# A change to a kernel

A Trainium2 kernel in Tile. Each change is traced through the code before it is run; then its result is given, and at the end why.

## The inputs

From the reference program:

~~~python
D_MODEL = 1024
BATCH = 1
SEQ = 256
DEPTH = 2
N_EVEN = (DEPTH + 1) // 2
N_ODD = DEPTH // 2
GLA_HEADS = 4
GLA_DK = 64
GLA_DV = 128
GLA_GATE_RANK = 16
GLA_GATE_TAU = 16.0
GLA_CHUNK = 64
DSA_HEADS = 4
DSA_HEAD_DIM = 128
IDX_HEADS = 8
IDX_DIM = 64
DSA_TOPK = 256
POOL_WINDOWS = (2, 4, 8, 16)
POOL_GROUPS = 4
POOL_CH = 128
SB_HEADS = 4
SB_HEAD_DIM = 128
BLOCK_Q = 128
ROPE_THETA = 10000.0
NORM_EPS = 1e-6
D_FF = ((8 * D_MODEL + 3 * 256 - 1) // (3 * 256)) * 256
AB_SPLITS = (GLA_HEADS * GLA_DK, GLA_HEADS * GLA_DK, GLA_HEADS * GLA_DV, GLA_GATE_RANK,
             GLA_HEADS * GLA_DV,
             DSA_HEADS * DSA_HEAD_DIM, DSA_HEADS * DSA_HEAD_DIM, DSA_HEADS * DSA_HEAD_DIM,
             IDX_HEADS * IDX_DIM, IDX_DIM, IDX_HEADS)
AB_IN = sum(AB_SPLITS)
D_MIX_AB = GLA_HEADS * GLA_DV + DSA_HEADS * DSA_HEAD_DIM
CD_SPLITS = (POOL_GROUPS * POOL_CH, SB_HEADS * SB_HEAD_DIM, SB_HEADS * SB_HEAD_DIM,
             SB_HEADS * SB_HEAD_DIM)
def setup_inputs(seed=0):
    out = dict(first_inputs(seed))
    for name, value in second_inputs(seed + 1).items():
        if name != "x":
            out[name + "_2"] = value
    return out
def setup_inputs(seed=0):
    import zlib
    import numpy as np
    out = dict(_drawn_inputs(seed))
    spreads = {}
    factors = {'gla_gate_b': 8.0,
     'dsa_q_norm': 5.413,
     'dsa_k_norm': 6.76,
     'sb_q_norm': 5.036,
     'sb_k_norm': 4.875,
     'lambda_q1_2': 6.035,
     'lambda_k1_2': 5.227,
     'lambda_q2_2': 2.91,
     'attn_subln_g_2': 4.968,
     'ffn_norm_g_2': 4.506,
     'final_norm_g_2': 2.716}
    for name, (base, spread) in spreads.items():
        noise = np.random.default_rng([zlib.crc32(name.encode()), seed]).standard_normal(out[name].shape)
        drawn = base * np.exp(spread * noise) if base else spread * noise
        out[name] = __import__('jax').numpy.asarray(drawn.astype(out[name].dtype))
    for name, factor in factors.items():
        out[name] = (out[name] * factor).astype(out[name].dtype)
    return out
~~~

## The kernel

This version passes the check below. Parts that the changes do not touch are left out, as marked.

~~~python
from contextlib import ExitStack
import numpy as np
import concourse.bass as bass
import concourse.tile as tile
from concourse import mybir
from concourse._compat import with_exitstack
F32 = mybir.dt.float32
F32R = mybir.dt.float32r
I32 = mybir.dt.int32
AF = mybir.ActivationFunctionType
ALU = mybir.AluOpType
AX = mybir.AxisListType
PSUM = bass.MemoryType.PSUM
P = 128
D = 1024
KD = 8
S = 256
DFF = 2816
KF = DFF // P
NEXP = 16
CAP = 34
NM = 16
L2 = S + NM
EPS = 1e-6
NEG = -1e30
TAKEN = -2e30
def _constants():
# ... lines 28 to 31 left out
    parts = {}
# ... lines 33 to 35 left out
    parts["ge"] = (i >= j)
    parts["ones"] = np.ones((P, P))
    parts["gb"] = (same & (i <= j)) / 16.0
    parts["gm"] = same * ((i <= j).astype(np.float64) - (i <= mid)) / 16.0
    parts["gl"] = (same & (i > j)) / 16.0
    parts["sel4"] = np.repeat(((r % 32) == 0)[:, None], P, axis=1)
    rot = np.zeros((P, P))
    for m in range(P):
        if m % 64 < 32:
            rot[m + 32, m] = -1.0
        else:
            rot[m - 32, m] = 1.0
    parts["rot"] = rot
    inv = (10000.0 ** (-(np.arange(64) / 64.0))).astype(np.float32)
    parts["invf"] = np.repeat(inv[None, :], P, axis=0)
    parts["iota1"] = np.repeat(np.arange(1, CAP + 1)[None, :], P, axis=0)
    offs, arrs = {}, []
    for which, names in enumerate((("ident", "lt", "ones", "rot", "iota1"),
                                   ("sel4", "ge", "gt", "gb", "gm", "gl", "invf"))):
        at = 0
        for n in names:
            offs[n] = (which, at, parts[n].shape[1])
            at += parts[n].shape[1]
        arrs.append(np.concatenate([np.asarray(parts[n], np.float32) for n in names], axis=1))
    inv2 = (10000.0 ** (-(np.arange(0, 64, 2) / 64.0))).astype(np.float32)
# ... lines 61 to 72 left out
        np.concatenate([band0, band1], axis=2).reshape(P, 4 * 384))
CONST, COFF, ROPE2, BAND = _constants()
VCOLS = {"c": (0, 8), "mn0": (8, 8), "fn0": (16, 8), "mn1": (24, 8), "fn1": (32, 8), "mn2": (40, 8),
         "pscale": (48, 4), "sbq": (52, 1), "sbk": (53, 1), "conv": (54, 12), "ab0": (66, 48), "ab1": (114, 48), "fn2": (162, 8)}
NVC = 170
ROWS = {"out_norm": (0, 128), "dq": (128, 128), "dk": (256, 128), "subln": (384, 128), "ffn2": (512, 1024),
        "final": (1536, 1024), "g00": (2560, 1024), "g10": (3584, 1024), "g01": (4608, 1024), "g11": (5632, 1024),
        "lam": (6656, 256)}
NROW = 6912
def _pack(v):
    a = {k: np.asarray(x) for k, x in v.items()}
    def cols(x):
        return x.reshape(-1, P).T
    def wchunks(w, n):
        k = w.shape[0] // P
        return w.reshape(k, P, w.shape[1] // n, n).transpose(2, 1, 0, 3)
# ... lines 89 to 91 left out
    vec = [cols(a["c"][0]), cols(a["mix_norm"][0]), cols(a["ffn_norm"][0]), cols(a["mix_norm"][1]),
           cols(a["ffn_norm"][1]), cols(a["mix_norm_g_2"][0]), cols(a["pool_scale"][0]), cols(a["sb_q_norm"][0]),
           cols(a["sb_k_norm"][0]), cols(a["conv_w_2"][0].reshape(-1)), cols(a["ada_b"][0]), cols(a["ada_b"][1]),
           cols(a["ffn_norm_g_2"][0])]
    out["vec"] = np.concatenate(vec, axis=1)
    rows = [a["gla_out_norm"][0], a["dsa_q_norm"][0], a["dsa_k_norm"][0], a["attn_subln_g_2"][0], a["ffn_norm_g_2"][0],
            a["final_norm_g_2"], a["ada_b"][0, 2048:3072], a["ada_b"][0, 5120:6144], a["ada_b"][1, 2048:3072],
            a["ada_b"][1, 5120:6144], a["lambda_q1_2"][0], a["lambda_k1_2"][0], a["lambda_q2_2"][0],
            a["lambda_k2_2"][0]]
    out["rows"] = np.concatenate([x.reshape(-1) for x in rows])
    out["ada"] = a["ada_w"].reshape(2, 2, 4, P, 6, 2, 512).transpose(0, 4, 5, 1, 3, 2, 6)
    w = a["ab_w_in"][0]
    out["abs"] = wchunks(np.concatenate([w[:, 3600:3664], w[:, 3664:3672], w[:, 1024:1040]], axis=1), 88)[0]
    order = [slice(3088, 3600), slice(1552, 2064), slice(2064, 2576), slice(2576, 3088), slice(0, 512),
             slice(512, 1024), slice(1040, 1552)]
    out["abw"] = np.stack([wchunks(w[:, s], 512)[0] for s in order])
    out["abo"] = wchunks(a["ab_w_out"][0], 1024)
# ... lines 109 to 128 left out
def tile_kernel(ctx: ExitStack, tc: tile.TileContext, A: dict, out: bass.AP, dbg=None):
    nc = tc.nc
    dbg = dbg or {}
    def dump(name, ap):
        if name in dbg:
            nc.gpsimd.dma_start(dbg[name], ap)
    def pool(name, bufs=1, **kw):
        return tc.tile_pool(name=name, bufs=bufs, reuse_waits="tile", **kw)
    con = ctx.enter_context(tc.tile_pool(name="con", bufs=1))
    small = ctx.enter_context(tc.tile_pool(name="small", bufs=4))
    xt = con.tile([P, 2, D], F32, name="xt")
    vec = con.tile([P, NVC], F32, name="vec")
    cst0 = con.tile([P, CONST[0].shape[1]], F32, name="cst0")
    csts = [cst0, None]
    nc.scalar.dma_start(vec, A["vec"])
    nc.scalar.dma_start(cst0, A["cst"])
    nc.scalar.dma_start(xt, A["x"])
    def C(n):
        which, o, w = COFF[n]
        return csts[which][:, o:o + w]
    def V(n):
        o, w = VCOLS[n]
        return vec[:, o:o + w]
    def row_src(n, parts=P):
        o, w = ROWS[n]
        ap = A["rows"]
        return bass.AP(tensor=ap.tensor, offset=ap.offset + o, ap=[[0, parts], [1, w]])
    def load_row(p, n, name, parts=P, **kw):
        t = p.tile([parts, ROWS[n][1]], F32, name=name, **kw)
        nc.scalar.dma_start(t, row_src(n, parts))
        return t
    ident = C("ident")
    mhalf = con.tile([P, 8], F32, name="mhalf")
    nc.gpsimd.memset(mhalf, -0.5)
    def rstd_of(ss, n, width, gain=None, parts=P):
        m = small.tile([P, 8], F32, name="rs_m")
        nc.vector.tensor_scalar(m[:parts, :n], ss, 1.0 / width, EPS, op0=ALU.mult, op1=ALU.add)
        r = small.tile([P, 8], F32, name="rs_r")
        nc.gpsimd.tensor_tensor(r[:parts, :n], m[:parts, :n], mhalf[:parts, :n], ALU.pow)
        if gain is not None:
            nc.vector.tensor_scalar(r[:parts, :n], r[:parts, :n], gain, None, op0=ALU.mult)
        return r[:parts, :n]
    def run_block1():
        with ExitStack() as b1:
            adap = b1.enter_context(pool("adap", 3))
            hp = b1.enter_context(pool("hp", 1))
            rawp = b1.enter_context(pool("rawp", 3))
            wsp = b1.enter_context(pool("wsp", 3))
            b1p = b1.enter_context(pool("b1p", 1))
            psm = b1.enter_context(pool("psm", 4, space=PSUM))
            pst = b1.enter_context(pool("pst", 2, space=PSUM))
            psa = b1.enter_context(pool("psa", 2, space=PSUM))
            csts[1] = b1p.tile([P, CONST[1].shape[1]], F32, name="cst1")
            nc.scalar.dma_start(csts[1], A["cst1"])
            def load_raw(src):
                t = rawp.tile([P, 4096], F32, name="raw")
                v = t[:, :src.shape[1] * src.shape[2]]
                nc.sync.dma_start(v.rearrange("p (a b) -> p a b", a=src.shape[1]), src)
                return v
            def split(raw):
                n = raw.shape[1]
                hi = wsp.tile([P, 1024], F32R, name="whi")
                lo = wsp.tile([P, 1024], F32R, name="wlo")
                nc.scalar.copy(hi[:, :n], raw)
                nc.vector.tensor_tensor(lo[:, :n], raw, hi[:, :n].bitcast(F32), ALU.subtract)
                return hi[:, :n], lo[:, :n]
            def mm3(ps, xh, xl, wh, wl, first, last):
                nc.tensor.matmul(ps, xh, wh, start=first, stop=False)
                nc.tensor.matmul(ps, xh, wl, start=False, stop=False)
                nc.tensor.matmul(ps, xl, wh, start=False, stop=last)
            TS = [slice(tt * P, (tt + 1) * P) for tt in range(2)]
            def linear(hh, hl, raw, width, evac):
                ps = [psm.tile([P, 512], F32, name="mm") for _ in range(2)]
                for pc in range(4):
                    wh, wl = split(raw[:, pc * 2 * width:(pc + 1) * 2 * width])
                    for tt in range(2):
                        for q in range(2):
                            k = pc * 2 + q
                            sl = slice(q * width, (q + 1) * width)
                            mm3(ps[tt][:, :width], hh[:, k, TS[tt]], hl[:, k, TS[tt]], wh[:, sl], wl[:, sl],
                                k == 0, k == KD - 1)
                for tt in range(2):
                    evac(tt, ps[tt])
            def linear_out(act, src, ks, g):
                ps = [[psm.tile([P, 512], F32, name="mm") for _ in range(2)] for _ in range(2)]
                todo = []
                def run(items, tt):
                    for k, wh, wl in items:
                        ah, al = act(k)
                        for n in range(2):
                            sl = slice(n * 512, (n + 1) * 512)
                            mm3(ps[tt][n], ah[:, TS[tt]], al[:, TS[tt]], wh[:, sl], wl[:, sl],
                                k == ks[0], k == ks[-1])
                for i, k in enumerate(ks):
                    if i % 4 == 0:
                        raw = load_raw(src[:, k:k + min(4, len(ks) - i)])
                    todo.append((k, *split(raw[:, (i % 4) * 1024:(i % 4 + 1) * 1024])))
                    if i < len(ks) - 3 or i == len(ks) - 1:
                        for tt in range(2):
                            run(todo, tt)
                        todo = []
                for tt in range(2):
                    for n in range(2):
                        sl = slice(n * 512, (n + 1) * 512)
                        y = b1p.tile([P, 512], F32, name="y_g")
                        nc.vector.tensor_tensor(y, ps[tt][n], g[:, sl], ALU.mult)
                        nc.vector.tensor_tensor(xt[:, tt, sl], xt[:, tt, sl], y, ALU.add)
            csil = b1p.tile([P, KD], F32, name="csil")
            nc.scalar.activation(csil, V("c"), AF.Silu)
            crep = b1p.tile([P, KD, 32], F32, name="crep")
            nc.vector.tensor_copy(crep, csil[:, :, None].to_broadcast([P, KD, 32]))
            mod = {}
            def ada(layer, part):
                is_gate = part in (2, 5)
                if is_gate:
                    g = mod[layer, part] = b1p.tile([P, D], F32, name=f"grow{layer}{part}", tag=f"grow{part}")
                    nc.scalar.dma_start(g, row_src(f"g{0 if part == 2 else 1}{layer}"))
                else:
                    t = mod[layer, part] = b1p.tile([P, KD], F32, name=f"mod{layer}{part}")
                    pc = pst.tile([P, 512], F32, name="tr")
                for half in range(2):
                    pa = psa.tile([P, 512], F32, name="ps_ada", tag="sa")
                    for rnd in range(2):
                        raw = adap.tile([P, 4, 512], F32, name="raw_a")
                        nc.sync.dma_start(raw, A["ada"][layer, part, half, rnd])
                        for grp in range(4):
                            nc.tensor.matmul(pa[grp * 32:(grp + 1) * 32, :], crep[:, rnd * 4 + grp, :], raw[:, grp],
                                             start=rnd == 0, stop=rnd == 1)
                    sa = b1p.tile([P, 512], F32, name="ada_sb")
                    nc.scalar.copy(sa, pa)
                    if is_gate:
                        pb = psa.tile([P, 512], F32, name="ps_adb", tag="sa")
                        nc.tensor.matmul(pb, C("sel4"), sa, start=True, stop=True)
                        nc.vector.tensor_tensor(g[:, half * 512:(half + 1) * 512], pb,
                                                g[:, half * 512:(half + 1) * 512], ALU.add)
                    else:
                        for q in range(4):
                            nc.tensor.matmul(pc[:, half * 4 + q:half * 4 + q + 1], sa[:, q * P:(q + 1) * P],
                                             C("sel4")[:, 0:1], start=True, stop=True)
                if not is_gate:
                    bias = V(f"ab{layer}")[:, part * 8:part * 8 + 8]
                    nc.vector.tensor_tensor(t, pc[:, :8], bias, ALU.add)
                    if part in (1, 4):
                        w = V(f"{'mn' if part == 1 else 'fn'}{layer}")
                        nc.vector.scalar_tensor_tensor(t, t, 1.0, w, op0=ALU.add, op1=ALU.mult)
            def norm_T(layer, which):
                a, b = mod[layer, 1 if which == 0 else 4], mod[layer, 0 if which == 0 else 3]
                hh = hp.tile([P, KD, S], F32R, name="hT_hi")
                hl = hp.tile([P, KD, S], F32R, name="hT_lo")
                with ExitStack() as nx:
                    np_ = nx.enter_context(pool("np", 2))
                    for tt in range(2):
                        xs = np_.tile([P, D], F32, name="xs")
                        ss = small.tile([P, 1], F32, name="nss")
                        nc.scalar.activation(xs, xt[:, tt], AF.Square, accum_out=ss)
                        r = rstd_of(ss, 1, D)
                        nc.vector.tensor_scalar(xs, xt[:, tt], r, None, op0=ALU.mult)
                        for k0 in (0, 4):
                            tr = pst.tile([P, 512], F32, name="tr")
                            for q in range(4):
                                nc.tensor.transpose(tr[:, q * P:(q + 1) * P], xs[:, (k0 + q) * P:(k0 + q + 1) * P], ident)
                            h = np_.tile([P, 4, P], F32, name="h_f")
                            for q in range(4):
                                k = k0 + q
                                nc.vector.tensor_scalar(h[:, q], tr[:, q * P:(q + 1) * P], a[:, k:k + 1], b[:, k:k + 1],
                                                        op0=ALU.mult, op1=ALU.add)
                            dst = hh[:, k0:k0 + 4, TS[tt]]
                            nc.scalar.copy(dst, h)
                            nc.vector.tensor_tensor(hl[:, k0:k0 + 4, TS[tt]], h, dst.bitcast(F32), ALU.subtract)
                return hh, hl
            def half_mix(tag):
                return [hp.tile([P, 4, S], F32R, name=f"mix_{tag}{n}", tag=f"{tag}_{n}") for n in ("hi", "lo")]
            def to_mixT(m, tt, src):
                mh, ml = m
                tr = pst.tile([P, 512], F32, name="tr")
                for q in range(4):
                    nc.tensor.transpose(tr[:, q * P:(q + 1) * P], src[:, q * P:(q + 1) * P], ident)
                tr3 = tr.rearrange("p (q t) -> p q t", q=4)
                dst = mh[:, :, TS[tt]]
                nc.scalar.copy(dst, tr3)
                nc.vector.tensor_tensor(ml[:, :, TS[tt]], tr3, dst.bitcast(F32), ALU.subtract)
            def ffn(layer, fill):
                hh, hl = norm_T(layer, 1)
                with ExitStack() as fx:
                    gp = fx.enter_context(pool("gp", 1))
                    gh = gp.tile([P, KF, S], F32R, name="gT_hi")
                    gl = gp.tile([P, KF, S], F32R, name="gT_lo")
                    for j in range(DFF // 256):
# ... lines 317 to 319 left out
                        ps = [psm.tile([P, 512], F32, name="mm") for _ in range(2)]
# ... lines 321 to 334 left out
                        for ft in range(2):
                            f = 2 * j + ft
                            sg = gp.tile([P, 256], F32, name="sg", bufs=2)
# ... lines 338 to 342 left out
            def head_rstd(ps):
                ss = small.tile([P, 4], F32, name="hss")
                jk = b1p.tile([P, P], F32, name="junk")
                for h in range(4):
                    nc.scalar.activation(jk, ps[:, h * P:(h + 1) * P], AF.Square, accum_out=ss[:, h:h + 1])
                return rstd_of(ss, 4, 128)
            def ab_mixer():
                with ExitStack() as mx:
                    mp = mx.enter_context(pool("mp", 1))
                    posi = mp.tile([P, 2], I32, name="posi")
                    nc.scalar.dma_start(posi, A["pos"])
                    posf = mp.tile([P, 2], F32, name="posf")
                    nc.vector.tensor_copy(posf, posi)
                    ang = mp.tile([P, 2, 64], F32, name="ang")
                    for tt in range(2):
                        nc.vector.tensor_scalar(ang[:, tt], C("invf"), posf[:, tt:tt + 1], None, op0=ALU.mult)
                    kk = mp.tile([P, 2, 64], F32, name="kk")
# ... lines 360 to 366 left out
                    sin = mp.tile([P, 2, 64], F32, name="sin")
                    cos = mp.tile([P, 2, 64], F32, name="cos")
# ... lines 369 to 373 left out
                    for n in ("dq", "dk"):
                        w = load_row(mp, n, f"w_{n}")
                        tcs = mp.tile([P, 2, 2, 64], F32, name=f"tc_{n}")
                        tsn = mp.tile([P, 2, 2, 64], F32, name=f"ts_{n}")
# ... lines 378 to 383 left out
                    ci = mp.tile([P, 2, 32], F32, name="ci")
                    si = mp.tile([P, 2, 2, 32], F32, name="si")
# ... lines 386 to 390 left out
                    bias = mp.tile([P, P], F32, name="cbias")
                    nc.vector.tensor_scalar(bias, C("ge"), -1.0, -NEG, op0=ALU.add, op1=ALU.mult)
                    raw = mp.tile([P, KD, 88], F32, name="raw_s", tag="vd")
# ... lines 394 to 398 left out
                    ikT = mp.tile([P, S], F32, name="ikT")
                    iw = mp.tile([P, 2, 8], F32, name="iw")
                    glT = mp.tile([32, S], F32, name="glT")
                    nc.gpsimd.memset(glT, 1.0)
                    def ev_small(tt, ps):
                        nc.vector.tensor_scalar(iw[:, tt], ps[:, 64:72], (8 ** -0.5) * (64 ** -0.5), None, op0=ALU.mult)
                        gl_ = tp.tile([P, 16], F32, name="gl_")
                        nc.vector.tensor_copy(gl_, ps[:, 72:88])
                        ik2 = tp.tile([P, 2, 2, 32], F32, name="ik2")
                        m2 = tp.tile([P, 2, 32], F32, name="ikm")
# ... lines 409 to 414 left out
                        tr = pst.tile([P, 512], F32, name="tr")
# ... lines 416 to 420 left out
                    def chunk(i):
                        return chunks[0] if i == 0 else load_raw(A["abw"][i])
                    def transpose_to(dst, src, eng):
                        tr = pst.tile([P, 512], F32, name="tr")
                        for q in range(4):
                            nc.tensor.transpose(tr[:, q * P:(q + 1) * P], src[:, q * P:(q + 1) * P], ident)
                        eng(dst, tr.rearrange("p (q t) -> p q t", q=4))
                    iqT = mp.tile([P, 4, S], F32, name="iqT")
                    qT = mp.tile([P, 4, S], F32, name="qT")
                    kT = mp.tile([P, 4, S], F32, name="kT")
                    rq = mp.tile([P, 2, 4], F32, name="rq")
                    def t5(n):
                        return tp.tile([P, 512], F32, name=n, tag="t5", bufs=5)
                    def ev_iq(tt, ps):
                        v = ps.rearrange("p (e h i) -> p e h i", e=8, h=2)
                        m1_, m2_ = t5("ro1"), t5("ro2")
                        m1 = m1_.rearrange("p (e h i) -> p e h i", e=8, h=2)
                        m2 = m2_.rearrange("p (e h i) -> p e h i", e=8, h=2)
                        nc.vector.tensor_tensor(m1, v, ci[:, tt, None, None, :].to_broadcast([P, 8, 2, 32]), ALU.mult)
                        for h in range(2):
                            nc.vector.tensor_tensor(m2[:, :, h], v[:, :, 1 - h],
                                                    si[:, tt, h, None, :].to_broadcast([P, 8, 32]), ALU.mult)
                        nc.gpsimd.tensor_tensor(m1_, m1_, m2_, ALU.add)
                        transpose_to(iqT[:, :, TS[tt]], m1_, nc.scalar.copy)
# ... lines 445 to 469 left out
                    def indexer(tt):
                        n = (tt + 1) * P
                        sc = tp.tile([P, n], F32, name=f"sc{tt}", bufs=1)
                        for hp_ in range(4):
                            pr = [psa.tile([P, 512], F32, name="ps_rel", tag="sa") for _ in range(2)]
# ... lines 475 to 477 left out
                            for s2 in range(2):
                                h = hp_ * 2 + s2
                                rl = tp.tile([P, S], F32, name="rl")
# ... lines 481 to 487 left out
                        m8 = tp.tile([P, 8], F32, name="m8")
# ... lines 489 to 499 left out
                    vd = mp.tile([P, 2, 512], F32, name="vd")
                    linear(hh, hl, chunk(3), 512, lambda tt, ps: nc.scalar.copy(vd[:, tt], ps))
                    m_dsa = half_mix("mA")
                    def dsa(tt):
                        n = (tt + 1) * P
                        po = psa.tile([P, 512], F32, name="ps_o", tag="sa")
                        mx_ = tp.tile([P, 4], F32, name="mx_")
                        sm_ = tp.tile([P, 4], F32, name="sm_")
                        for h in range(4):
                            pl = pst.tile([P, 512], F32, name="tr")
                            nc.tensor.matmul(pl[:, :n], qT[:, h, TS[tt]], kT[:, h, :n], start=True, stop=True)
                            lg = tp.tile([P, S], F32, name="lg")
# ... lines 512 to 516 left out
                            tr = pst.tile([P, 512], F32, name="tr")
                            for kt in range(tt + 1):
                                nc.tensor.transpose(tr[:, TS[kt]], lg[:, TS[kt]], ident)
                            pT = tp.tile([P, S], F32, name="pT")
# ... lines 521 to 524 left out
                        rc = tp.tile([P, 4], F32, name="rc_")
# ... lines 526 to 531 left out
                    gup = mp.tile([17, S], F32, name="gup", tag="ikT")
                    nc.scalar.dma_start(gup, A["gate"])
                    onorm = load_row(mp, "out_norm", "onorm")
                    ga = mp.tile([P, 2, S], F32, name="ga")
                    dec = mp.tile([P, 2, 4], F32, name="dec")
                    ee = mp.tile([P, 2, 2, S], F32, name="ee")
                    ee2 = mp.tile([P, 2, 2, S], F32, name="ee2")
                    e1, e2, e3, e4 = ee[:, 0], ee[:, 1], ee2[:, 0], ee2[:, 1]
                    pz = psa.tile([P, 512], F32, name="ps_z", tag="sa")
# ... lines 541 to 548 left out
                    pd = pst.tile([P, 512], F32, name="tr")
# ... lines 550 to 554 left out
                    for tt in range(2):
                        pb = psa.tile([P, 512], F32, name="ps_b", tag="sa")
                        nc.tensor.matmul(pb[:, :256], C("gb"), ga[:, tt], start=True, stop=True)
                        nc.tensor.matmul(pb[:, 256:], C("gm"), ga[:, tt], start=True, stop=True)
                        pl = psa.tile([P, 512], F32, name="ps_l", tag="sa")
                        nc.tensor.matmul(pl[:, :256], C("gl"), ga[:, tt], start=True, stop=True)
# ... lines 561 to 567 left out
                    qkaT = mp.tile([P, 2, 2, S], F32, name="qkaT", tag="iqT")
                    qaT, kaT = qkaT[:, 0], qkaT[:, 1]
                    qkd = mp.tile([P, 2, 2, S], F32, name="qkd", tag="vd")
                    qdT, kd = qkd[:, 0], qkd[:, 1]
                    def ev_gqk(tt, ps):
                        q_, k_ = ps[:, :256], ps[:, 256:]
                        three = tp.tile([P, 3, 256], F32, name="three", bufs=1)
                        nc.vector.scalar_tensor_tensor(three[:, 0], q_, 0.125, e1[:, tt], op0=ALU.mult, op1=ALU.mult)
                        nc.vector.tensor_tensor(three[:, 1], k_, e2[:, tt], ALU.mult)
                        nc.vector.scalar_tensor_tensor(three[:, 2], q_, 0.125, e4[:, tt], op0=ALU.mult, op1=ALU.mult)
                        nc.vector.tensor_tensor(kd[:, tt], k_, e3[:, tt], ALU.mult)
                        for i, dst in enumerate((qaT, kaT, qdT)):
                            tr = pst.tile([P, 512], F32, name="tr")
                            for pr_ in range(2):
                                nc.tensor.transpose(tr[:, pr_ * P:(pr_ + 1) * P], three[:, i, pr_ * P:(pr_ + 1) * P], ident)
                            nc.scalar.copy(dst[:, :, TS[tt]], tr[:, :256].rearrange("p (a t) -> p a t", a=2))
                    linear(hh, hl, chunk(4), 512, ev_gqk)
                    vg = mp.tile([P, 2, 512], F32, name="vg", tag="ee")
                    linear(hh, hl, chunk(5), 512, lambda tt, ps: nc.scalar.copy(vg[:, tt], ps))
                    st = [None] + [mp.tile([P, 2, 2, P], F32, name=f"st{i}", tag=t)
# ... lines 588 to 590 left out
                    for cn in range(3):
                        tt, b0 = cn // 2, (cn % 2) * 64
                        pk = psa.tile([P, 512], F32, name="ps_kv", tag="sa")
# ... lines 594 to 608 left out
                    for tt in range(2):
# ... lines 610 to 612 left out
                        for s2 in range(2):
                            hs = slice(s2 * 64, (s2 + 1) * 64)
                            pa = psa.tile([P, 512], F32, name="ps_at", tag="sa")
# ... lines 616 to 620 left out
                        po = psa.tile([P, 512], F32, name="ps_og", tag="sa")
# ... lines 622 to 641 left out
                    def ev_gr(tt, ps):
                        sg = t5("sgr")
                        nc.scalar.activation(sg, ps, AF.Silu)
                        nc.vector.tensor_tensor(sg, sg, ogs[tt], ALU.mult)
                        dump(f"ogla{tt}", sg)
                        to_mixT(m_gla, tt, sg)
# ... lines 648 to 650 left out
            def cd_mixer():
# ... lines 652 to 654 left out
                with ExitStack() as mx:
                    mp = mx.enter_context(pool("mp1", 1))
                    tp = mx.enter_context(pool("tp1", 2))
                    qT = mp.tile([P, 4, S], F32, name="qT1")
                    kT = mp.tile([P, 4, S], F32, name="kT1")
                    band = mp.tile([P, 4, 384], F32, name="band")
                    pw = mp.tile([P, 4, P], F32, name="poolw")
                    nc.scalar.dma_start(band.rearrange("p a b -> p (a b)"), A["band"])
                    nc.scalar.dma_start(pw, A["poolw"])
                    def chunk(i):
                        return load_raw(A["cdw"][i])
                    def ev(dst, col, extra):
                        def f(tt, ps):
                            r = head_rstd(ps)
                            if extra is not None:
                                r2 = tp.tile([P, 4], F32, name="r2_")
                                nc.vector.tensor_scalar(r2, r, extra, None, op0=ALU.mult)
                                r = r2
                            t = tp.tile([P, 512], F32, name="qks")
# ... lines 674 to 676 left out
                            tr = pst.tile([P, 512], F32, name="tr")
# ... lines 678 to 687 left out
                    def stick(h):
                        pz = psa.tile([P, 512], F32, name="ps_z1", tag="sa")
                        nc.tensor.matmul(pz[:, :256], kT[:, h, :P], qT[:, h, :], start=True, stop=True)
                        nc.tensor.matmul(pz[:, 256:384], kT[:, h, P:], qT[:, h, P:], start=True, stop=True)
                        l = tp.tile([P, 384], F32, name="l_")
# ... lines 693 to 695 left out
                        sp = tp.tile([P, 384], F32, name="sp_")
                        nc.vector.scalar_tensor_tensor(sp, pz[:, :384], 0.0, l, op0=ALU.max, op1=ALU.add)
                        zl = tp.tile([P, 384], F32, name="zl_")
# ... lines 699 to 701 left out
                        pf = psa.tile([P, 512], F32, name="ps_f1", tag="sa")
                        nc.tensor.matmul(pf[:, :256], C("gt"), sp[:, :256], start=True, stop=False)
                        nc.tensor.matmul(pf[:, 128:256], C("ones"), sp[:, 256:384], start=False, stop=True)
                        nc.tensor.matmul(pf[:, 256:384], C("gt"), sp[:, 256:384], start=True, stop=True)
                        nc.vector.tensor_tensor(zl, zl, pf[:, :384], ALU.subtract)
                        w = tp.tile([P, 384], F32, name=f"wT{h}", bufs=1)
# ... lines 708 to 713 left out
                    us = mp.tile([P, 2, 512], F32, name="us")
                    linear(hh, hl, chunk(3), 512, lambda tt, ps: nc.scalar.copy(us[:, tt], ps))
                    ada(1, 4)
                    vs = mp.tile([P, 2, 512], F32, name="vs")
                    linear(hh, hl, chunk(2), 512, lambda tt, ps: nc.scalar.copy(vs[:, tt], ps))
                    for g in range(4):
                        gs = slice(g * P, (g + 1) * P)
                        pp = psa.tile([P, 512], F32, name="ps_p", tag="sa")
                        nc.tensor.matmul(pp[:, :256], us[:, 0, gs], band[:, g, :256], start=True, stop=False)
                        nc.tensor.matmul(pp[:, 128:256], us[:, 1, gs], band[:, g, 256:], start=False, stop=True)
                        pd = tp.tile([P, 256], F32, name="pd_")
                        nc.scalar.copy(pd, pp[:, :256])
                        py = psa.tile([P, 512], F32, name="ps_py", tag="sa")
                        nc.tensor.matmul(py[:, :256], pw[:, g], pd, start=True, stop=True)
                        yy = tp.tile([P, 256], F32, name="yy_")
# ... lines 729 to 732 left out
                    for tt in range(2):
                        po = psa.tile([P, 512], F32, name="ps_o1", tag="sa")
# ... lines 735 to 739 left out
                        ob = tp.tile([P, 512], F32, name="ob_")
                        nc.scalar.copy(ob, po)
                        dump(f"osb{tt}", ob)
                        to_mixT(m_sb, tt, ob)
                return lambda k: [t[:, k % 4] for t in (m_pool if k < 4 else m_sb)]
            ada(0, 0)
            ada(0, 1)
            mix = ab_mixer()
            linear_out(mix, A["abo"][0], [4, 5, 6, 7, 0, 1, 2, 3], mod[0, 2])
            dump("xm0", xt)
            ffn(0, {0: [(0, 5)], 3: [(1, 0)], 6: [(1, 1)], 9: [(1, 2)]})
            dump("xf0", xt)
# ... lines 752 to 757 left out
    with ExitStack() as late:
        mtp = late.enter_context(pool("mtp", 1))
        m2 = mtp.tile([NM, D], F32, name="meta")
        nc.scalar.dma_start(m2, A["meta"])
        rawp = late.enter_context(pool("rawp2", 4))
        def load_raw(src):
            t = rawp.tile([P, 8192], F32, name="raw2")
            if len(src.shape) == 4:
                v = t.rearrange("p (a b c) -> p a b c", a=src.shape[1], b=src.shape[2])
            else:
                v = t.rearrange("p (a b) -> p a b", a=src.shape[1])
            nc.sync.dma_start(v, src)
            return t
        TOK = [(NM, P), (NM + P, P), (0, NM)]
        def res(i):
            return xt[:, i] if i < 2 else m2
        def run_mixer2():
            with ExitStack() as b2:
# ... lines 776 to 780 left out
                def split(raw):
                    hi = wsp.tile([P, 512], F32R, name="whi2")
                    lo = wsp.tile([P, 512], F32R, name="wlo2", bufs=2)
                    nc.scalar.copy(hi, raw)
                    nc.vector.tensor_tensor(lo, raw, hi.bitcast(F32), ALU.subtract)
                    return hi, lo
                hh = hp.tile([P, KD, L2], F32R, name="h2T_hi")
                hl = hp.tile([P, KD, L2], F32R, name="h2T_lo")
                with ExitStack() as nx:
                    np_ = nx.enter_context(pool("np2", 2))
                    for i in (2, 0, 1):
                        t0, n = TOK[i]
                        xs = np_.tile([P, D], F32, name="xs2")
                        ss = small.tile([P, 1], F32, name="nss")
# ... lines 795 to 797 left out
                        for k0 in (0, 4):
                            tr = pst.tile([P, 512], F32, name="tr2")
# ... lines 800 to 802 left out
                            h = np_.tile([P, 4, P], F32, name="h2_f")
# ... lines 804 to 812 left out
                rope = mp.tile([P, 2, L2], F32, name="rope")
                nc.scalar.dma_start(rope, A["rope2"])
                subln = load_row(mp, "subln", "subln")
                lam4 = tp.tile([1, 4, 64], F32, name="lam4", tag="ta", bufs=3)
                nc.scalar.dma_start(lam4.rearrange("p a b -> p (a b)"), row_src("lam", 1))
                lv = tp.tile([1, 2, 64], F32, name="lv", tag="ta", bufs=3)
                ls = mp.tile([1, 2], F32, name="ls")
# ... lines 820 to 823 left out
                nl = mp.tile([1, 1], F32, name="nl")
# ... lines 825 to 827 left out
                pl0 = psa.tile([P, 512], F32, name="ps_lam", tag="sa")
                nc.tensor.matmul(pl0[:, :1], C("ones")[:1, :], nl, start=True, stop=True)
                nlam = mp.tile([P, 1], F32, name="nlam")
                nc.vector.tensor_copy(nlam, pl0[:, :1])
                cur = {}
                def in_proj(i, evac):
# ... lines 834 to 836 left out
                    ps = [psm.tile([P, 512], F32, name="mm2") for _ in range(4)]
# ... lines 838 to 846 left out
                cx = mp.tile([P, 4, L2], F32, name="cx")
                in_proj(0, lambda b, ps: nc.scalar.copy(cx[:, b], ps))
                cb = mp.tile([P, 4, L2], F32, name="cb")
                in_proj(1, lambda b, ps: nc.scalar.copy(cb[:, b], ps))
                mch = mp.tile([P, 4, L2], F32R, name="mc_hi")
                mcl = mp.tile([P, 4, L2], F32R, name="mc_lo")
                mtm = mp.tile([P, KD, 32], F32, name="mt_meta")
                cw = V("conv").rearrange("p (j b) -> p j b", j=3)
                def ev_cc(b, ps):
                    u = tp.tile([P, L2 + 2], F32, name="cu", tag="ta", bufs=3)
# ... lines 857 to 859 left out
                    y = tp.tile([P, L2], F32, name="cy", tag="ta", bufs=3)
# ... lines 861 to 868 left out
                qT = mp.tile([P, 4, L2], F32, name="qT2", tag="cx")
                kT = mp.tile([P, 4, L2], F32, name="kT2", tag="cb")
                def ev_rope(dst):
                    def f(b, ps):
                        t = tp.tile([P, L2], F32, name="rp0", tag="ta", bufs=3)
                        nc.scalar.copy(t, ps)
                        pr = psa.tile([P, 512], F32, name="ps_rot", tag="sa")
                        nc.tensor.matmul(pr[:, :L2], C("rot"), t, start=True, stop=True)
                        m = tp.tile([P, L2], F32, name="rp1", tag="ta", bufs=3)
                        nc.vector.tensor_tensor(m, pr[:, :L2], rope[:, 1], ALU.mult)
                        nc.gpsimd.tensor_tensor(t, t, rope[:, 0], ALU.mult)
                        nc.vector.tensor_tensor(dst[:, b], t, m, ALU.add)
                    return f
                in_proj(3, ev_rope(qT))
                in_proj(4, ev_rope(kT))
                v2 = mp.tile([P, 3, 4, P], F32, name="v2")
                def ev_v(b, ps):
                    t = tp.tile([P, L2], F32, name="rp0", tag="ta", bufs=3)
                    nc.scalar.copy(t, ps)
                    tr = pst.tile([P, 512], F32, name="tr2")
                    for kt, n in enumerate((P, P, NM)):
                        nc.tensor.transpose(tr[:n, kt * P:(kt + 1) * P], t[:, kt * P:kt * P + n], ident)
                    nc.vector.tensor_copy(v2[:, :2, b], tr[:, :256].rearrange("p (a d) -> p a d", a=2))
                    nc.vector.tensor_copy(v2[:NM, 2, b], tr[:NM, 256:384])
                in_proj(5, ev_v)
                mah = hp.tile([P, 4, L2], F32R, name="ma_hi", tag="h2T_hi")
                mal = hp.tile([P, 4, L2], F32R, name="ma_lo", tag="h2T_lo")
                def softmax_pair(parts, h, cols):
                    ss2 = [psm.tile([P, 512], F32, name="mm2") for _ in range(2)]
                    mx_ = tp.tile([P, 2], F32, name="mx2")
                    sm_ = tp.tile([P, 2], F32, name="sm2")
                    e = [tp.tile([P, L2], F32, name=f"e2{j}", tag="ta" if j else "tb", bufs=3 if j else 2) for j in range(2)]
# ... lines 901 to 916 left out
                    tr = pst.tile([P, 512], F32, name="tr2")
                    for kt, w in enumerate((P, P, NM)):
                        nc.tensor.transpose(tr[:w, kt * P:(kt + 1) * P], e[0][:, kt * P:kt * P + w], ident)
                    aT = tp.tile([P, 3, P], F32, name="aT2")
# ... lines 921 to 923 left out
                def pv(po, n, aT, h, o0):
                    for kt, w in enumerate((P, P, NM)):
                        nc.tensor.matmul(po[:n, h * P:(h + 1) * P], aT[:w, kt, o0:o0 + n], v2[:w, kt, h], start=kt == 0,
                                         stop=kt == 2)
                for i in (2, 0, 1):
                    t0, n = TOK[i]
                    n = max(n, 32)
                    po = psa.tile([P, 512], F32, name="ps_o2", tag="sa")
# ... lines 932 to 938 left out
                    ss = small.tile([P, 4], F32, name="hss")
                    jk = tp.tile([P, P], F32, name="junk2", tag="tb", bufs=2)
# ... lines 941 to 943 left out
                    oa = tp.tile([P, 512], F32, name="oa2", bufs=1)
# ... lines 945 to 948 left out
                    tr = pst.tile([P, 512], F32, name="tr2")
# ... lines 950 to 959 left out
                ps = [[psm.tile([P, 512], F32, name="mm2") for _ in range(2)] for _ in range(2)]
                pm = psa.tile([P, 512], F32, name="ps_m2", tag="sa")
# ... lines 962 to 991 left out
        with ExitStack() as b3:
# ... lines 993 to 998 left out
            def p1(n):
                return psc.tile([P, 512], F32, name=n, tag="ps_c")
            wr = mp.tile([P, KD, NEXP], F32, name="wr")
# ... lines 1002 to 1004 left out
            hr = [mp.tile([P, D], F32, name=f"hr{i}") for i in range(2)] + [mp.tile([NM, D], F32, name="hr2")]
            xT = mp.tile([P, KD, L2], F32, name="xT", tag="big")
            r3 = mp.tile([P, 3], F32, name="r3")
            nc.gpsimd.memset(r3, 1.0)
            pl = pst.tile([P, 512], F32, name="tr4")
# ... lines 1010 to 1018 left out
            for i in (0, 1, 2):
                t0, n = TOK[i]
                ss = small.tile([P, 1], F32, name="nss")
# ... lines 1022 to 1026 left out
            af = mp.tile([P, 3, NEXP], F32, name="af")
            mx = mp.tile([P, 3], F32, name="mx3")
            def bc(t):
                return t[:, :, None].to_broadcast([P, 3, NEXP])
# ... lines 1031 to 1042 left out
            wk = mp.tile([NEXP, L2], F32, name="wk")
            nc.vector.tensor_copy(wk, pt[:NEXP, :L2])
            v8 = mp.tile([NEXP, 8], F32, name="v8")
# ... lines 1046 to 1055 left out
            sel = mp.tile([P, 3, NEXP], F32, name="sel")
            nc.vector.tensor_copy(sel, ptk[:, :3 * NEXP].rearrange("p (a b) -> p a b", a=3))
            pp = p1("ps_pos")[:, :3 * NEXP].rearrange("p (a b) -> p a b", a=3)
            nc.tensor.matmul(pp[:, 2], C("lt")[:NM, :], sel[:NM, 2], start=True, stop=True)
            nc.tensor.matmul(pp[:, 0], C("ones")[:NM, :], sel[:NM, 2], start=True, stop=False)
            nc.tensor.matmul(pp[:, 0], C("lt"), sel[:, 0], start=False, stop=True)
            nc.tensor.matmul(pp[:, 1], C("ones")[:NM, :], sel[:NM, 2], start=True, stop=False)
            nc.tensor.matmul(pp[:, 1], C("ones"), sel[:, 0], start=False, stop=False)
            nc.tensor.matmul(pp[:, 1], C("lt"), sel[:, 1], start=False, stop=True)
            pos = mp.tile([P, 3, NEXP], F32, name="pos")
# ... lines 1066 to 1069 left out
            oh = mp.tile([P, 3, NEXP, CAP], F32, name="oh")
            Sa = mp.tile([P, 2, NEXP, CAP], F32, name="Sa")
            GROUPS = {0: 2, 2: 4, 6: 4, 10: 4, 14: 2}
            gather = {}
            def gather_group(e0):
# ... lines 1075 to 1081 left out
                xg = ep.tile([P, KD, 4 * CAP], F32, name="xgT", bufs=2)
# ... lines 1083 to 1097 left out
            for e in range(NEXP):
                xg, c0 = gather[e]
                cs = slice(c0, c0 + CAP)
                pg = psg.tile([P, 4, 512], F32, name="ps_gu")
# ... lines 1102 to 1110 left out
                sT = ep.tile([P, S], F32, name="sT", bufs=2)
                pt = pst.tile([P, 512], F32, name="tr4")
# ... lines 1113 to 1116 left out
                hb = mp.tile([P, 2048], F32, name="hb", tag="big")
# ... lines 1118 to 1121 left out
                hT = ep.tile([P, 16, CAP], F32, name="hTe", bufs=2)
                for b in range(2):
                    pt = pst.tile([P, 512], F32, name="tr4")
# ... lines 1125 to 1131 left out
                pd = psd.tile([P, 512], F32, name="ps_dn")
# ... lines 1133 to 1140 left out
                ye = ep.tile([P, 512], F32, name="ye", bufs=2)
                for n_ in range(2):
                    nc.scalar.copy(ye[n_ * 64:n_ * 64 + CAP], pd[n_ * 64:n_ * 64 + CAP])
                for tt in range(2):
                    for n_ in range(2):
                        b0 = n_ * 64
                        pc = psc.tile([P, 512], F32, name="ps_c")
# ... lines 1148 to 1151 left out
            for tt in range(2):
                ss = small.tile([P, 1], F32, name="nss")
                yo = mp.tile([P, D], F32, name=f"yo{tt}", tag=f"hr{tt}")
# ... lines 1155 to 1158 left out
_OUTS = [((1, S, D), "float32")]
def kernel(**inputs):
# ... lines 1161 to 1164 left out
    for name, a in _pack(inputs).items():
        arrays[f"in_{name}_dram"] = a
        aps[name] = nc.dram_tensor(f"in_{name}_dram", a.shape, mybir.dt.from_np(a.dtype), kind="ExternalInput").ap()
    out = nc.dram_tensor("out_0_dram", _OUTS[0][0], F32, kind="ExternalOutput").ap()
# ... lines 1169 to 1173 left out
~~~

## The check

Each version is built for the chip and then run in the instruction-level simulator with its race detector on. The run must end, and the outputs must be finite and agree with the reference within bounds. A version can fail by a data race, a semaphore race, a deadlock, NaN or inf, wrong values, a read of memory that it has not written, or a refusal by the build. The simulator fills memory that was never written with NaN and refuses most reads of bytes that still belong to an earlier tile. Tile gives a tile its slot at its first write; tiles of one tag take their slots in the order in which the code first writes them, while other ready work may be reordered; a deadlock over slots is found when the kernel is built.

## Change 1, to the kernel above

~~~diff
--- before.py
+++ after.py
@@ -38,7 +38,7 @@
     parts["gb"] = (same & (i <= j)) / 16.0
     parts["gm"] = same * ((i <= j).astype(np.float64) - (i <= mid)) / 16.0
     parts["gl"] = (same & (i > j)) / 16.0
-    parts["sel4"] = np.repeat(((r % 32) == 0)[:, None], P, axis=1)
+    parts["sel4"] = ((r % 32) == 0)[:, None]
     rot = np.zeros((P, P))
     for m in range(P):
         if m % 64 < 32:
@@ -50,8 +50,8 @@
     parts["invf"] = np.repeat(inv[None, :], P, axis=0)
     parts["iota1"] = np.repeat(np.arange(1, CAP + 1)[None, :], P, axis=0)
     offs, arrs = {}, []
-    for which, names in enumerate((("ident", "lt", "ones", "rot", "iota1"),
-                                   ("sel4", "ge", "gt", "gb", "gm", "gl", "invf"))):
+    for which, names in enumerate((("ident", "lt", "ones", "rot", "iota1", "sel4"),
+                                   ("ge", "gt", "gb", "gm", "gl", "invf"))):
         at = 0
         for n in names:
             offs[n] = (which, at, parts[n].shape[1])
@@ -99,7 +99,8 @@
             a["ada_b"][1, 5120:6144], a["lambda_q1_2"][0], a["lambda_k1_2"][0], a["lambda_q2_2"][0],
             a["lambda_k2_2"][0]]
     out["rows"] = np.concatenate([x.reshape(-1) for x in rows])
-    out["ada"] = a["ada_w"].reshape(2, 2, 4, P, 6, 2, 512).transpose(0, 4, 5, 1, 3, 2, 6)
+    out["ada0"] = a["ada_w"][0, :, :2048].reshape(KD, P, 2, 2, 512).transpose(2, 3, 1, 0, 4)
+    out["ada"] = a["ada_w"].reshape(2, 4, 2, P, 6, D).transpose(0, 4, 1, 3, 2, 5)
     w = a["ab_w_in"][0]
     out["abs"] = wchunks(np.concatenate([w[:, 3600:3664], w[:, 3664:3672], w[:, 1024:1040]], axis=1), 88)[0]
     order = [slice(3088, 3600), slice(1552, 2064), slice(2064, 2576), slice(2576, 3088), slice(0, 512),
@@ -140,9 +141,7 @@
     vec = con.tile([P, NVC], F32, name="vec")
     cst0 = con.tile([P, CONST[0].shape[1]], F32, name="cst0")
     csts = [cst0, None]
-    nc.scalar.dma_start(vec, A["vec"])
-    nc.scalar.dma_start(cst0, A["cst"])
-    nc.scalar.dma_start(xt, A["x"])
+    nc.sync.dma_start(vec, A["vec"])
     def C(n):
         which, o, w = COFF[n]
         return csts[which][:, o:o + w]
@@ -170,7 +169,7 @@
         return r[:parts, :n]
     def run_block1():
         with ExitStack() as b1:
-            adap = b1.enter_context(pool("adap", 3))
+            adap = b1.enter_context(pool("adap", 2))
             hp = b1.enter_context(pool("hp", 1))
             rawp = b1.enter_context(pool("rawp", 3))
             wsp = b1.enter_context(pool("wsp", 3))
@@ -179,7 +178,6 @@
             pst = b1.enter_context(pool("pst", 2, space=PSUM))
             psa = b1.enter_context(pool("psa", 2, space=PSUM))
             csts[1] = b1p.tile([P, CONST[1].shape[1]], F32, name="cst1")
-            nc.scalar.dma_start(csts[1], A["cst1"])
             def load_raw(src):
                 t = rawp.tile([P, 4096], F32, name="raw")
                 v = t[:, :src.shape[1] * src.shape[2]]
@@ -238,39 +236,54 @@
             crep = b1p.tile([P, KD, 32], F32, name="crep")
             nc.vector.tensor_copy(crep, csil[:, :, None].to_broadcast([P, KD, 32]))
             mod = {}
+            def load_a(src):
+                t = adap.tile([P, 2048], F32, name="raw_a")
+                nc.sync.dma_start(t.rearrange("p (a b) -> p a b", a=src.shape[1]), src)
+                return t
+            def ada_cols(layer, part, pc):
+                t = mod[layer, part] = b1p.tile([P, KD], F32, name=f"mod{layer}{part}")
+                bias = V(f"ab{layer}")[:, part * 8:part * 8 + 8]
+                nc.vector.tensor_tensor(t, pc, bias, ALU.add)
+                if part in (1, 4):
+                    w = V(f"{'mn' if part == 1 else 'fn'}{layer}")
+                    nc.vector.scalar_tensor_tensor(t, t, 1.0, w, op0=ALU.add, op1=ALU.mult)
+            def ada_first(part, raws):
+                pc = psa.tile([P, 512], F32, name="ps_ac", tag="sa")
+                for half in range(2):
+                    pa = pst.tile([P, 512], F32, name="tr")
+                    for k in range(KD):
+                        grp = k % 4
+                        nc.tensor.matmul(pa[grp * 32:(grp + 1) * 32, :], crep[:, k, :],
+                                         raws[half][:, k * 512:(k + 1) * 512], start=k < 4, stop=k >= 4)
+                    sa = b1p.tile([P, 512], F32, name="ada_sb", tag="y_g")
+                    nc.scalar.copy(sa, pa)
+                    for q in range(4):
+                        nc.tensor.matmul(pc[:, half * 4 + q:half * 4 + q + 1], sa[:, q * P:(q + 1) * P],
+                                         C("sel4"), start=True, stop=True)
+                ada_cols(0, part, pc[:, :8])
             def ada(layer, part):
-                is_gate = part in (2, 5)
-                if is_gate:
+                acc = b1p.tile([P, D], F32, name="ada_acc")
+                for k in range(KD):
+                    if k % 2 == 0:
+                        raw = load_a(A["ada"][layer, part, k // 2])
+                    w = raw[:, (k % 2) * D:(k % 2 + 1) * D]
+                    if k == 0:
+                        nc.vector.tensor_scalar(acc, w, csil[:, 0:1], None, op0=ALU.mult)
+                    else:
+                        nc.vector.scalar_tensor_tensor(acc, w, csil[:, k:k + 1], acc, op0=ALU.mult, op1=ALU.add)
+                if part in (2, 5):
                     g = mod[layer, part] = b1p.tile([P, D], F32, name=f"grow{layer}{part}", tag=f"grow{part}")
-                    nc.scalar.dma_start(g, row_src(f"g{0 if part == 2 else 1}{layer}"))
+                    nc.sync.dma_start(g, row_src(f"g{0 if part == 2 else 1}{layer}"))
+                    for half in range(2):
+                        hs = slice(half * 512, (half + 1) * 512)
+                        pb = psa.tile([P, 512], F32, name="ps_adb", tag="sa")
+                        nc.tensor.matmul(pb, C("ones"), acc[:, hs], start=True, stop=True)
+                        nc.vector.tensor_tensor(g[:, hs], pb, g[:, hs], ALU.add)
                 else:
-                    t = mod[layer, part] = b1p.tile([P, KD], F32, name=f"mod{layer}{part}")
                     pc = pst.tile([P, 512], F32, name="tr")
-                for half in range(2):
-                    pa = psa.tile([P, 512], F32, name="ps_ada", tag="sa")
-                    for rnd in range(2):
-                        raw = adap.tile([P, 4, 512], F32, name="raw_a")
-                        nc.sync.dma_start(raw, A["ada"][layer, part, half, rnd])
-                        for grp in range(4):
-                            nc.tensor.matmul(pa[grp * 32:(grp + 1) * 32, :], crep[:, rnd * 4 + grp, :], raw[:, grp],
-                                             start=rnd == 0, stop=rnd == 1)
-                    sa = b1p.tile([P, 512], F32, name="ada_sb")
-                    nc.scalar.copy(sa, pa)
-                    if is_gate:
-                        pb = psa.tile([P, 512], F32, name="ps_adb", tag="sa")
-                        nc.tensor.matmul(pb, C("sel4"), sa, start=True, stop=True)
-                        nc.vector.tensor_tensor(g[:, half * 512:(half + 1) * 512], pb,
-                                                g[:, half * 512:(half + 1) * 512], ALU.add)
-                    else:
-                        for q in range(4):
-                            nc.tensor.matmul(pc[:, half * 4 + q:half * 4 + q + 1], sa[:, q * P:(q + 1) * P],
-                                             C("sel4")[:, 0:1], start=True, stop=True)
-                if not is_gate:
-                    bias = V(f"ab{layer}")[:, part * 8:part * 8 + 8]
-                    nc.vector.tensor_tensor(t, pc[:, :8], bias, ALU.add)
-                    if part in (1, 4):
-                        w = V(f"{'mn' if part == 1 else 'fn'}{layer}")
-                        nc.vector.scalar_tensor_tensor(t, t, 1.0, w, op0=ALU.add, op1=ALU.mult)
+                    for q in range(8):
+                        nc.tensor.matmul(pc[:, q:q + 1], acc[:, q * P:(q + 1) * P], C("ones")[:, 0:1], start=True, stop=True)
+                    ada_cols(layer, part, pc[:, :8])
             def norm_T(layer, which):
                 a, b = mod[layer, 1 if which == 0 else 4], mod[layer, 0 if which == 0 else 3]
                 hh = hp.tile([P, KD, S], F32R, name="hT_hi")
@@ -742,8 +755,12 @@
                         dump(f"osb{tt}", ob)
                         to_mixT(m_sb, tt, ob)
                 return lambda k: [t[:, k % 4] for t in (m_pool if k < 4 else m_sb)]
-            ada(0, 0)
-            ada(0, 1)
+            nc.sync.dma_start(cst0, A["cst"])
+            first = [load_raw(A["ada0"][0, half]) for half in range(2)]
+            nc.sync.dma_start(xt, A["x"])
+            nc.sync.dma_start(csts[1], A["cst1"])
+            ada_first(0, first)
+            ada_first(1, [load_raw(A["ada0"][1, half]) for half in range(2)])
             mix = ab_mixer()
             linear_out(mix, A["abo"][0], [4, 5, 6, 7, 0, 1, 2, 3], mod[0, 2])
             dump("xm0", xt)
~~~

### Trace

1. The diff, hunk by hunk.
 - `sel4` shrinks from [128,128] to [128,1].
 - `sel4` moves from the second constant array to the end of the first; `csts[0]` grows by one column and `csts[1]` loses 128.
 - `out["ada"]` gets a new layout, and `out["ada0"]` is new.
 - The `vec` load moves to the sync queue; the `cst0` and `xt` loads leave the head of the kernel.
 - `adap` goes from 3 to 2 slots, and the `cst1` load leaves its place.
 - `ada` is rewritten with `load_a`, `ada_cols`, `ada_first`, a new b1p tile `ada_acc`, `ada_sb` under tag `y_g`, and changed use of tags `sa` and `tr`.
 - The tail issues `cst0`, two `raw` loads, `xt` and `cst1`, then two `ada_first` calls.

2. Constants. The first array holds ident, lt, ones and rot at 128 columns each, iota1 at 34, then sel4 at 1, so `offs["sel4"] = (0, 546, 1)` and the width is 547. `cst0` takes its width from `CONST[0].shape[1]`. The old `np.repeat(..., P, axis=1)` concatenated with [P,n] arrays, so `[:, None]` alone gives [P,1]. The second array is 5*128 + 64 = 704 wide. Does a printed line still want 128 columns of sel4? The only printed use is `C("sel4"), start=True, stop=True)` in `ada_first`, as a moving operand with N=1. The old gate use with sel4 as the stationary operand is removed. `_constants` and `kernel` are partly left out; no printed line fixes an offset by number.

3. `ada0`. `a["ada_w"][0, :, :2048].reshape(KD, P, 2, 2, 512)` has axes k, p, part, half, column; `transpose(2, 3, 1, 0, 4)` gives part, half, p, k, column. `A["ada0"][0, half]` is [128,8,512]. In `load_raw`, 8*512 = 4096 fills the tile exactly, and the view `a=8` matches. The slice `raws[half][:, k * 512:(k + 1) * 512]` is therefore weight rows k*128+p. At k=0, k=4 and k=7 the groups are 0, 0 and 3; the stationary operand is `crep[:, k, :]`, and `cols` stores `c` as c[k*128+p]. Old indexing had k = rnd*4+grp, the same pairing.

4. Accumulation in `pa`. Quadrant 0 receives k=0 with `start=k < 4` true, then k=4 with start false and stop true; quadrant 3 receives k=3 and then k=7. Could the starts of k=1..3 clear the bits of quadrant 0? The Trainium skill's PSUM page says `first_mm` clears the bank only over the 32-partition quadrants the matmul writes, so the four groups stand apart. All 128 partitions are written before `nc.scalar.copy(sa, pa)`. sel4 picks rows 0, 32, 64 and 96, one per group, and those four partial sums together cover all eight k.

5. `pc` in `ada_first`. Columns `half * 4 + q` run 0..3, then 4..7, each one matmul with start and stop. A later start clears bits but not data, and nothing adds to an earlier column. `ada_cols(0, part, pc[:, :8])` reads eight columns, all written. VectorE has a single PSUM input there; `bias` is in SBUF.

6. New `ada` layout. `reshape(2, 4, 2, P, 6, D)` gives layer, pair, member, p, part, column; 4*2*128 = 1024 and 6*1024 = 6144. After `transpose(0, 4, 1, 3, 2, 5)`, `A["ada"][layer, part, k // 2]` is [128,2,1024]. `load_a` views 2048 as 2 by 1024. k=0 reads pair 0 columns 0:1024, k=3 reads pair 1 columns 1024:2048, k=7 reads pair 3 columns 1024:2048. Row number is (2*pair+member)*128+p = k*128+p, agreeing with `csil[:, k:k + 1]`.

7. The vector chain. k=0 writes all of `acc`; k=1..7 computes `(w * csil[:,k]) + acc` back into `acc`. Is the in-place write safe? Output and `in1` are the same elements in the same order, and a two-tensor op is not in the split 2-port mode by the VectorE page. Each step reads the result of the one before on the same engine; that page warns DRAIN does not cover such a read, but these are tile accesses and the semaphores are generated from tracked dependencies. Scalar operands are [P,1] SBUF at partition 0, and both tensor inputs start at partition 0, so no quadrant mismatch arises.

8. Reduction over partitions. For gates, `nc.tensor.matmul(pb, C("ones"), acc[:, hs], ...)` gives every output row the sum over p, 512 fp32 in one bank. For the others, `acc[:, q * P:(q + 1) * P]` against `C("ones")[:, 0:1]` puts column q*128+m at partition m, column q, the layout of `V("ab…")`. The total equals the old one up to fp32 summation order. Could the changed rounding move a selection in the router? Both forms are fp32, with differences near the last bits; that is a small residual risk which the printed lines cannot quantify.

9. Gate rows. `nc.sync.dma_start(g, row_src(...))` precedes both adds into `g[:, hs]`, so each half is written before it is read. Tag `grow2` has one slot: layer 1's first write must wait for `linear_out`'s reads of layer 0's. The printed order puts that `linear_out` before `ffn(0, ...)`. Its inputs are earlier in the code than the waiting DMA on sync, so no cycle forms from printed lines; some `ada` calls are left out.

10. Slots. `raw` has 3: loads one and two serve part 0, the third serves part 1 half 0, and the fourth reuses slot 0 after the eight matmuls of part 0 half 0. Those need only `crep` and `first[0]`, both written before. `raw_a` has 2: at k=4 the third load waits for the k=0 and k=1 vector ops, which do not depend on it. `ada_sb` and `y_g` share one slot: half 1's copy waits for half 0's four matmuls, which need `cst0`, queued ahead of the raws. `linear_out`'s `y` comes later.

11. PSUM slots. `ada_first` holds one `sa` for `pc` and one `tr` at a time; nothing else is live yet. `ada` takes either one `tr` or, one after another, two `sa`. That is no more than the old version, which also took `sa` for the columns. The pools still total 4+2+2 = 8 banks.

12. Moved loads. `csil` reads `V("c")`, preceded by `nc.sync.dma_start(vec, A["vec"])`. `ident = C("ident")` merely forms a view. The first read of `cst0` is sel4 in `ada_first`, after `nc.sync.dma_start(cst0, A["cst"])`. `xt` is first read in `norm_T` and `csts[1]` inside `ab_mixer`, both called afterward. Are shapes changed? Only the widths of `cst0` and `cst1`, in source and tile alike; the same sources and destinations are used, and plain copies from sync are legal.

13. Space. adap falls 8 KiB, cst1 falls 512 bytes, the separate `ada_sb` 2 KiB goes away, `ada_acc` adds 4 KiB, and cst0 adds 4 bytes. The net is smaller.

14. Weighing. No step ended in a fault. The riskiest new access is the chained accumulation in `acc` read by the ones matmuls; `for k in range(KD)` with k == 0 writing the full tile closes it, together with the layout arithmetic of step 6. Remaining doubt lies in left-out uses of sel4 and in rounding sensitivity. The forecast is a pass.

Verdict before the run: it passes the check (chance of passing: 88 in 100).

### Result

The version passed the check.

## Why change 1 passed

A near version read memory that it had not written, or went out of bounds:

~~~text
RuntimeError: Attempt to read data for sbuf tensor cst1_91 (id: 10) accessed memory that's uninitialized
~~~

From that version to this one (the hunks that bear on the fault; 4 others are left out):

~~~diff
--- before.py
+++ after.py
@@ -51,6 +51,6 @@
     parts["iota1"] = np.repeat(np.arange(1, CAP + 1)[None, :], P, axis=0)
     offs, arrs = {}, []
-    for which, names in enumerate((("ident", "lt", "ones", "rot", "iota1"),
-                                   ("sel4", "ge", "gt", "gb", "gm", "gl", "invf"))):
+    for which, names in enumerate((("ident", "lt", "ones", "rot", "iota1", "sel4"),
+                                   ("ge", "gt", "gb", "gm", "gl", "invf"))):
         at = 0
         for n in names:
@@ -249,18 +248,17 @@
                     w = V(f"{'mn' if part == 1 else 'fn'}{layer}")
                     nc.vector.scalar_tensor_tensor(t, t, 1.0, w, op0=ALU.add, op1=ALU.mult)
-            def ada_first(part):
-                pc = pst.tile([P, 512], F32, name="tr")
+            def ada_first(part, raws):
+                pc = psa.tile([P, 512], F32, name="ps_ac", tag="sa")
                 for half in range(2):
-                    pa = psa.tile([P, 512], F32, name="ps_ada", tag="sa")
-                    for rnd in range(2):
-                        raw = load_a(A["ada0"][part, half, rnd])
-                        for grp in range(4):
-                            nc.tensor.matmul(pa[grp * 32:(grp + 1) * 32, :], crep[:, rnd * 4 + grp, :],
-                                             raw[:, grp * 512:(grp + 1) * 512], start=rnd == 0, stop=rnd == 1)
-                    sa = b1p.tile([P, D], F32, name="ada_sb", tag="ada_acc")
-                    nc.scalar.copy(sa[:, :512], pa)
+                    pa = pst.tile([P, 512], F32, name="tr")
+                    for k in range(KD):
+                        grp = k % 4
+                        nc.tensor.matmul(pa[grp * 32:(grp + 1) * 32, :], crep[:, k, :],
+                                         raws[half][:, k * 512:(k + 1) * 512], start=k < 4, stop=k >= 4)
+                    sa = b1p.tile([P, 512], F32, name="ada_sb", tag="y_g")
+                    nc.scalar.copy(sa, pa)
                     for q in range(4):
                         nc.tensor.matmul(pc[:, half * 4 + q:half * 4 + q + 1], sa[:, q * P:(q + 1) * P],
-                                         C("sel4")[:, 0:1], start=True, stop=True)
+                                         C("sel4"), start=True, stop=True)
                 ada_cols(0, part, pc[:, :8])
             def ada(layer, part):
@@ -759,10 +756,10 @@
                         to_mixT(m_sb, tt, ob)
                 return lambda k: [t[:, k % 4] for t in (m_pool if k < 4 else m_sb)]
-            ada_first(0)
-            with tc.issue_after(last_load[0]):
-                nc.sync.dma_start(csts[1], A["cst1"])
-                nc.sync.dma_start(xt, A["x"])
-                nc.sync.dma_start(cst0, A["cst"])
-            ada_first(1)
+            nc.sync.dma_start(cst0, A["cst"])
+            first = [load_raw(A["ada0"][0, half]) for half in range(2)]
+            nc.sync.dma_start(xt, A["x"])
+            nc.sync.dma_start(csts[1], A["cst1"])
+            ada_first(0, first)
+            ada_first(1, [load_raw(A["ada0"][1, half]) for half in range(2)])
             mix = ab_mixer()
             linear_out(mix, A["abo"][0], [4, 5, 6, 7, 0, 1, 2, 3], mod[0, 2])
~~~

The riskiest place is the first read of a constant now that its load has moved. `ada_first` reads `C("sel4")` as a matmul operand, and it is called before `ab_mixer`. In this version `sel4` is the last member of the first constant array, so `C("sel4")` is a view of `cst0`. `nc.sync.dma_start(cst0, A["cst"])` stands in the code before `ada_first(0, first)`, so the dependency tracker sees write, then read, and adds the wait.

The near version kept `sel4` in the second array, which is `csts[1]`. It called `ada_first(0)` first and wrote `nc.sync.dma_start(csts[1], A["cst1"])` only afterward. The read of `C("sel4")[:, 0:1]` thus preceded its only writer in code order. No write-to-read dependency existed, and `tc.issue_after(last_load[0])` ordered only the load behind an earlier DMA. The message names `cst1_91`, the tile holding `sel4` there; it does not name the instruction, but the only printed read of that tile ahead of its load is this one.

The rule comes from the code and the message: dependencies follow the order in which the code writes and reads, so a load traced after its reader cannot feed it. `xt` and `csts[1]` are loaded in code before the call of `ab_mixer`. The first printed read of `csts[1]`, `C("invf")`, is in `ab_mixer`; those of `xt` are in the helpers `norm_T` and `linear_out`, and no printed call of either comes before the loads.

On a chip. No chip run of this version is shown, and a pass in the simulator leaves that open.

The trace in hindsight. The forecast was right. Step 12 decided it, by naming the writer ahead of the first read: "The first read of `cst0` is sel4 in `ada_first`, after `nc.sync.dma_start(cst0, A["cst"])`". Step 2 supports it: offset 546, width 547 and 704 recount correctly. The pass settles the doubt in step 8 about rounding for the check's inputs, and those in steps 9 and 14 about left-out `ada` calls and left-out uses of `sel4`. The final weighing called the `acc` chain the riskiest access, while the near run shows the moved constant loads were the more fragile place.

To carry over. When loads of constants are moved later in Tile code, find which tile each constant lives in and check that its load is written before the first helper call that reads it. An issue-order edge behind another DMA does not supply a missing write-before-read.
